# Moving the PSUM columns for the RMSNorm sums of squares into two banks chosen by output unit, with the matching reduction

A Trainium2 kernel in raw Bass, reviewed for correctness before it was run.

## The reference

~~~python
import math, functools
import jax, jax.numpy as jnp
from jax import lax
import numpy as np
D_MODEL = 1024
BATCH = 1
SEQ = 128
DEPTH = 2
DEC_BATCH = 1
DEC_SEQ = 512
PAST_LEN = 128
GRID_W = 64
H_A = 6
DA = 32
V_A = 2 * DA
W_B = 256
CONV_W = 3
H_C = 6
NOPE_C = 64
ROPE_C = 32
QK_C = NOPE_C + ROPE_C
V_C = 64
Q_RANK = 192
KV_RANK = 128
IN_COLS = 2 * H_A * 2 * DA + H_A * V_A + 3 * W_B + Q_RANK + KV_RANK + ROPE_C
MIX_W = H_A * V_A + W_B + H_C * V_C
D_FF = 2816
N_EXPERTS = 8
TOP_K = 2
MOE_FF = 1024
N_DENSE = (DEPTH + 1) // 2
N_MOE = DEPTH // 2
ROPE_THETA = 10000.0
Q_BLOCK = 128
EPS = 1e-6
F32 = jnp.float32
kernel_name = 'hybrid_diffattn_shortconv_mla_denoise_step'
def rmsnorm(x, g):
    xf = x.astype(F32)
    y = xf * lax.rsqrt(jnp.mean(xf * xf, axis=-1, keepdims=True) + EPS)
    return (y * g.astype(F32)).astype(x.dtype)
def split_in(proj):
    sizes = (H_A * 2 * DA, H_A * 2 * DA, H_A * V_A, W_B, W_B, W_B, Q_RANK, KV_RANK, ROPE_C)
    outs = []
    start = 0
    for s in sizes:
        outs.append(proj[..., start:start + s])
        start += s
    return outs
def grid_positions(T):
    t = jnp.arange(T, dtype=jnp.int32)
    return (t // GRID_W).astype(F32), (t % GRID_W).astype(F32)
def axial_rope(x, rows, cols):
    half = x.shape[-1] // 2
    n = half // 2
    inv = jnp.power(ROPE_THETA, -jnp.arange(n, dtype=F32) / n)
    shape = (rows.shape[0],) + (1,) * (x.ndim - 3) + (n,)
    def rot(xh, pos):
        ang = pos[:, None] * inv[None, :]
        cos = jnp.cos(ang).reshape(shape).astype(x.dtype)
        sin = jnp.sin(ang).reshape(shape).astype(x.dtype)
        x1, x2 = xh[..., :n], xh[..., n:]
        return jnp.concatenate([x1 * cos - x2 * sin, x1 * sin + x2 * cos], axis=-1)
    return jnp.concatenate([rot(x[..., :half], rows), rot(x[..., half:], cols)], axis=-1)
def rope_tail(x, rows, cols):
    return jnp.concatenate([x[..., :NOPE_C], axial_rope(x[..., NOPE_C:], rows, cols)], axis=-1)
def sweep_query_blocks(fn, q):
    B, T = q.shape[:2]
    nb = T // Q_BLOCK
    qb = jnp.moveaxis(q.reshape((B, nb, Q_BLOCK) + q.shape[2:]), 1, 0)
    out = jnp.moveaxis(lax.map(fn, qb), 0, 1)
    return out.reshape((B, T) + out.shape[3:])
def diff_attention(q, k, v, lam):
    scale = DA ** -0.5
    def block(qb):
        s = jnp.einsum('bqhcd,bkhcd->bhcqk', qb, k).astype(F32) * scale
        p = jax.nn.softmax(s, axis=-1)
        w = p[:, :, 0] - lam * p[:, :, 1]
        return jnp.einsum('bhqk,bkhe->bqhe', w.astype(v.dtype), v)
    return sweep_query_blocks(block, q)
def softmax_attention(q, k, v):
    scale = QK_C ** -0.5
    def block(qb):
        s = jnp.einsum('bqhd,bkhd->bhqk', qb, k).astype(F32) * scale
        p = jax.nn.softmax(s, axis=-1)
        return jnp.einsum('bhqk,bkhe->bqhe', p.astype(v.dtype), v)
    return sweep_query_blocks(block, q)
def conv3_centred(u, w, b):
    L = u.shape[-2]
    pad = [(0, 0)] * (u.ndim - 2) + [(1, 1), (0, 0)]
    up = jnp.pad(u, pad)
    return up[..., 0:L, :] * w[0] + up[..., 1:L + 1, :] * w[1] + up[..., 2:L + 2, :] * w[2] + b
def mla_keys(ckv_n, k_rope, w_kb, w_vb, knorm_c):
    B, S = ckv_n.shape[:2]
    k_nope = (ckv_n @ w_kb).reshape(B, S, H_C, NOPE_C)
    v = (ckv_n @ w_vb).reshape(B, S, H_C, V_C)
    k_r = jnp.broadcast_to(k_rope[:, :, None, :], (B, S, H_C, ROPE_C))
    k = rmsnorm(jnp.concatenate([k_nope, k_r], axis=-1), knorm_c)
    return k, v
def swiglu(x, wg, wu, wd):
    return (jax.nn.silu(x @ wg) * (x @ wu)) @ wd
def moe_ffn(x, router_w, wg, wu, wd):
    B, T, D = x.shape
    xt = x.reshape(B * T, D)
    logits = (xt @ router_w).astype(F32)
    topv, topi = lax.top_k(logits, TOP_K)
    gates = jax.nn.softmax(topv, axis=-1)
    combine = jnp.sum(jax.nn.one_hot(topi, N_EXPERTS, dtype=F32) * gates[..., None], axis=1).astype(x.dtype)
    out = jnp.zeros_like(xt)
    for e in range(N_EXPERTS):
        out = out + combine[:, e:e + 1] * swiglu(xt, wg[e], wu[e], wd[e])
    return out.reshape(B, T, D)
def token_mixer(h, lw, lam, l_init, ctx):
    B, T, _ = h.shape
    a_q, a_k, a_v, b_b, b_c, b_x, c_q, c_kv, c_kr = split_in(h @ lw['w_in'])
    q_a = rmsnorm(a_q.reshape(B, T, H_A, 2, DA), lw['qnorm_a'])
    k_a = rmsnorm(a_k.reshape(B, T, H_A, 2, DA), lw['knorm_a'])
    v_a = a_v.reshape(B, T, H_A, V_A)
    q_c = rmsnorm((rmsnorm(c_q, lw['norm_qa']) @ lw['w_qb']).reshape(B, T, H_C, QK_C), lw['qnorm_c'])
    ckv_n = rmsnorm(c_kv, lw['norm_kva'])
    k_c, v_c = mla_keys(ckv_n, c_kr, lw['w_kb'], lw['w_vb'], lw['knorm_c'])
    u = b_c * b_x
    if ctx is None:
        state = (k_a, v_a, ckv_n, c_kr)
        ka_all, va_all, kc_all, vc_all = k_a, v_a, k_c, v_c
        conv = conv3_centred(u, lw['conv_w'], lw['conv_b'])
    else:
        state = None
        rows, cols = grid_positions(T)
        q_a = axial_rope(q_a, rows, cols)
        k_a = axial_rope(k_a, rows, cols)
        q_c = rope_tail(q_c, rows, cols)
        k_c = rope_tail(k_c, rows, cols)
        ctx_k, ctx_v, ctx_ckv, ctx_kr = ctx
        kc_ctx, vc_ctx = mla_keys(ctx_ckv, ctx_kr, lw['w_kb'], lw['w_vb'], lw['knorm_c'])
        ka_all = jnp.concatenate([ctx_k, k_a], axis=1)
        va_all = jnp.concatenate([ctx_v, v_a], axis=1)
        kc_all = jnp.concatenate([kc_ctx, k_c], axis=1)
        vc_all = jnp.concatenate([vc_ctx, v_c], axis=1)
        rows_n = T // GRID_W
        conv = conv3_centred(u.reshape(B, rows_n, GRID_W, W_B), lw['conv_w'], lw['conv_b']).reshape(B, T, W_B)
    o_a = diff_attention(q_a, ka_all, va_all, lam)
    o_a = rmsnorm(o_a, lw['subln_a']) * (1.0 - l_init)
    o_c = softmax_attention(q_c, kc_all, vc_all)
    o_b = b_b * conv
    y = jnp.concatenate([o_a.reshape(B, T, H_A * V_A), o_b, o_c.reshape(B, T, H_C * V_C)], axis=-1) @ lw['w_out']
    return y, state
def trunk_layer(x, mod, lw, lam, l_init, ffn, ctx):
    shift1, scale1, gate1, shift2, scale2, gate2 = jnp.split(mod, 6, axis=-1)
    h = rmsnorm(x, lw['norm_mix']) * (1 + scale1) + shift1
    y, state = token_mixer(h, lw, lam, l_init, ctx)
    x = x + gate1 * y
    h = rmsnorm(x, lw['norm_ffn']) * (1 + scale2) + shift2
    x = x + gate2 * ffn(h)
    return x, state
def setup_inputs(seed: int = 0) -> dict:
    key = jax.random.key(seed)
    ks = iter(jax.random.split(key, 64))
    def nrm(shape, scale=1.0):
        return scale * jax.random.normal(next(ks), shape, jnp.float32)
    def gain(shape):
        return 1.0 + 0.05 * nrm(shape)
    s = D_MODEL ** -0.5
    return {
        'x_prompt': nrm((BATCH, SEQ, D_MODEL)),
        'x_sample': nrm((DEC_BATCH, DEC_SEQ, D_MODEL)),
        'cache_diff_k': nrm((DEC_BATCH, DEPTH, PAST_LEN, H_A, 2, DA)),
        'cache_diff_v': nrm((DEC_BATCH, DEPTH, PAST_LEN, H_A, V_A)),
        'cache_mla_ckv': nrm((DEC_BATCH, DEPTH, PAST_LEN, KV_RANK)),
        'cache_mla_krope': nrm((DEC_BATCH, DEPTH, PAST_LEN, ROPE_C)),
        'c': nrm((DEC_BATCH, D_MODEL)),
        'c_ctx': nrm((D_MODEL,)),
        'w_ada': nrm((DEPTH, D_MODEL, 6 * D_MODEL), 0.5 * s),
        'b_ada': nrm((DEPTH, 6 * D_MODEL), 0.02),
        'norm_mix': gain((DEPTH, D_MODEL)),
        'norm_ffn': gain((DEPTH, D_MODEL)),
        'w_in': nrm((DEPTH, D_MODEL, IN_COLS), s),
        'qnorm_a': gain((DEPTH, DA)),
        'knorm_a': gain((DEPTH, DA)),
        'lambda_q1': nrm((DEPTH, DA), 0.1),
        'lambda_k1': nrm((DEPTH, DA), 0.1),
        'lambda_q2': nrm((DEPTH, DA), 0.1),
        'lambda_k2': nrm((DEPTH, DA), 0.1),
        'subln_a': gain((DEPTH, V_A)),
        'conv_w': nrm((DEPTH, CONV_W, W_B), CONV_W ** -0.5),
        'conv_b': nrm((DEPTH, W_B), 0.02),
        'norm_qa': gain((DEPTH, Q_RANK)),
        'w_qb': nrm((DEPTH, Q_RANK, H_C * QK_C), Q_RANK ** -0.5),
        'norm_kva': gain((DEPTH, KV_RANK)),
        'w_kb': nrm((DEPTH, KV_RANK, H_C * NOPE_C), KV_RANK ** -0.5),
        'w_vb': nrm((DEPTH, KV_RANK, H_C * V_C), KV_RANK ** -0.5),
        'qnorm_c': gain((DEPTH, QK_C)),
        'knorm_c': gain((DEPTH, QK_C)),
        'w_out': nrm((DEPTH, MIX_W, D_MODEL), MIX_W ** -0.5),
        'ffn_w_gate': nrm((N_DENSE, D_MODEL, D_FF), s),
        'ffn_w_up': nrm((N_DENSE, D_MODEL, D_FF), s),
        'ffn_w_down': nrm((N_DENSE, D_FF, D_MODEL), D_FF ** -0.5),
        'router_w': nrm((N_MOE, D_MODEL, N_EXPERTS), s),
        'moe_w_gate': nrm((N_MOE, N_EXPERTS, D_MODEL, MOE_FF), s),
        'moe_w_up': nrm((N_MOE, N_EXPERTS, D_MODEL, MOE_FF), s),
        'moe_w_down': nrm((N_MOE, N_EXPERTS, MOE_FF, D_MODEL), MOE_FF ** -0.5),
    }
def reference(x_prompt, x_sample, cache_diff_k, cache_diff_v, cache_mla_ckv, cache_mla_krope, c, c_ctx,
              w_ada, b_ada, norm_mix, norm_ffn, w_in, qnorm_a, knorm_a, lambda_q1, lambda_k1, lambda_q2,
              lambda_k2, subln_a, conv_w, conv_b, norm_qa, w_qb, norm_kva, w_kb, w_vb, qnorm_c, knorm_c,
              w_out, ffn_w_gate, ffn_w_up, ffn_w_down, router_w, moe_w_gate, moe_w_up, moe_w_down):
    xp = x_prompt
    xs = x_sample
    st_k, st_v, st_ckv, st_kr = [], [], [], []
    for l in range(DEPTH):
        lw = {
            'w_in': w_in[l], 'w_out': w_out[l], 'norm_mix': norm_mix[l], 'norm_ffn': norm_ffn[l],
            'qnorm_a': qnorm_a[l], 'knorm_a': knorm_a[l], 'subln_a': subln_a[l],
            'conv_w': conv_w[l], 'conv_b': conv_b[l],
            'norm_qa': norm_qa[l], 'w_qb': w_qb[l], 'norm_kva': norm_kva[l],
            'w_kb': w_kb[l], 'w_vb': w_vb[l], 'qnorm_c': qnorm_c[l], 'knorm_c': knorm_c[l],
        }
        l_init = 0.8 - 0.6 * math.exp(-0.3 * l)
        lam = (jnp.exp(jnp.sum(lambda_q1[l].astype(F32) * lambda_k1[l].astype(F32)))
               - jnp.exp(jnp.sum(lambda_q2[l].astype(F32) * lambda_k2[l].astype(F32))) + l_init)
        i = l // 2
        if l % 2 == 0:
            ffn = functools.partial(swiglu, wg=ffn_w_gate[i], wu=ffn_w_up[i], wd=ffn_w_down[i])
        else:
            ffn = functools.partial(moe_ffn, router_w=router_w[i], wg=moe_w_gate[i], wu=moe_w_up[i], wd=moe_w_down[i])
        mod_ctx = (jax.nn.silu(c_ctx)[None, :] @ w_ada[l] + b_ada[l])[:, None, :]
        mod_lat = (jax.nn.silu(c) @ w_ada[l] + b_ada[l])[:, None, :]
        xp, st = trunk_layer(xp, mod_ctx, lw, lam, l_init, ffn, None)
        st_k.append(st[0])
        st_v.append(st[1])
        st_ckv.append(st[2])
        st_kr.append(st[3])
        ctx = (cache_diff_k[:, l], cache_diff_v[:, l], cache_mla_ckv[:, l], cache_mla_krope[:, l])
        xs, _ = trunk_layer(xs, mod_lat, lw, lam, l_init, ffn, ctx)
    new_diff_k = jnp.stack(st_k, axis=1)
    new_diff_v = jnp.stack(st_v, axis=1)
    new_mla_ckv = jnp.stack(st_ckv, axis=1)
    new_mla_krope = jnp.stack(st_kr, axis=1)
    return (xp, xs, new_diff_k, new_diff_v, new_mla_ckv, new_mla_krope)
_drawn_inputs = setup_inputs
def setup_inputs(seed=0):
    import zlib
    import numpy as np
    out = dict(_drawn_inputs(seed))
    spreads = {}
    factors = {'cache_mla_ckv': 4.728,
     'cache_mla_krope': 8.0,
     'qnorm_a': 8.0,
     'lambda_q1': 8.0,
     'lambda_k1': 7.572,
     'lambda_q2': 8.0,
     'lambda_k2': 5.39,
     'subln_a': 3.91,
     'conv_b': 8.0,
     'norm_qa': 8.0,
     'qnorm_c': 8.0,
     'knorm_c': 8.0}
    for name, (base, spread) in spreads.items():
        noise = np.random.default_rng([zlib.crc32(name.encode()), seed]).standard_normal(out[name].shape)
        drawn = base * np.exp(spread * noise) if base else spread * noise
        out[name] = __import__('jax').numpy.asarray(drawn.astype(out[name].dtype))
    for name, factor in factors.items():
        out[name] = (out[name] * factor).astype(out[name].dtype)
    return out
~~~

## The kernel before

This version failed with a data race:

~~~text
PsumBankConflict: PSUM bank conflict (core 0): DVE READ(PS) and the earlier PE WRITE(PS) both use PSUM bank 6, partitions 0-31, and nothing orders them: the earlier instruction is PE instruction #2264 and engine DVE is only synchronized with PE instructions through #2254. Two engines may not access one 2048-byte PSUM bank within the same 32-partition quadrant at the same time, reads included and whether or not their bytes overlap (here partitions 0-127 on PE and 0-127 on DVE): the bank is one single-ported RAM per partition and the hardware does not arbitrate. On trn2 the NEFF runs to completion and NRT reports TRAINIUM_NC_ERROR_TYPE_PSUM_COLLISION (NRT_EXEC_COMPLETED_WITH_ERR, code 1004), a colliding read can return corrupted data and a colliding Activation or DVE write is mostly dropped; measured for every pairing of a PE write, an Activation read or write and a DVE read or write in one block, clean across quadrants and across banks. Order the two with a semaphore wait, or put them on different banks. (neuron-cc's scheduler fences such pairs, in a pass concourse does not run; Tile serializes the accesses to each PSUM bank.)
Prior Instruction I-12623 :  PE Matmult out=[dt.float32@PS_set+3401:[[4096, 128], [1, 1]]] in=[dt.float32@ones_158_set:[[128, 128], [1, 1]], dt.float32@HM_81_set+1152:[[1280, 128], [1, 128]]] start_tensor_calc=True stop_tensor_calc=True tile_size=(128, 128) tile_position=(0, 0)  update:S[sq_used]++1
[cut]
~~~

Parts that the change does not touch are left out, as marked.

~~~python
import math
from contextlib import ExitStack
import numpy as np
import concourse.bass as bass
from concourse import mybir
P = 128
D_MODEL, KC = 1024, 8
CTX, LAT = 128, 512
TOK = CTX + LAT
NT = TOK // P
HALF = TOK // 2
DEPTH = 2
HEADS = 6
DA, VA_W = 32, 64
NOPE, ROPE_W = 64, 32
QK = NOPE + ROPE_W
Q_RANK, KV_RANK = 192, 128
QR = Q_RANK // 2
A_W = HEADS * 2 * DA
W_B = 256
C_W = Q_RANK + KV_RANK + ROPE_W
IN_COLS = 3 * A_W + 3 * W_B + C_W
B_COL = 3 * A_W
C_COL = B_COL + 3 * W_B
PROJ = [(0, A_W), (A_W, A_W), (C_COL, C_W), (2 * A_W, A_W)]
D_FF, EXPERTS, MOE_FF = 2816, 8, 1024
GRID_W = 64
EPS = 1e-6
KEYS = 5 * P
KT_TILES = 6
RAW_SLOTS = 4
UNIT = 2048
ADA_COLS = 512
HEAD_COLS = 5 * D_MODEL
ADA_BLOCKS = HEAD_COLS // ADA_COLS
N_ADA = 2 * ADA_BLOCKS
MOD_HEAD = HEAD_COLS // P
N_DOTS = DEPTH * 48 - MOD_HEAD
DOT_BUFS = 3
U_CONV, U_QKV, U_LATENT, U_OUT, U_FFN = 0, 3, 11, 12, 16
ROUND = 12
DENSE_ROUNDS = 2
TAIL_FF = D_FF - DENSE_ROUNDS * MOE_FF
TAIL_PAIRS = TAIL_FF // 256
FFN_UNITS = [DENSE_ROUNDS * ROUND + 2 * TAIL_PAIRS + 4, 0]
LAYER_U = [N_ADA, N_ADA + U_FFN + FFN_UNITS[0]]
SMALL_W = HEADS * QK * 2 + 2 * A_W
R_MIX, R_FFN, R_BADA, R_CW, R_CB, R_QA, N_ROWS = 0, 8, 16, 64, 70, 72, 74
G_QA, G_KA, G_SUB, G_KV, G_QC, G_KC, G_W = 0, 32, 64, 128, 256, 352, 448
M_SHIFT1, M_SCALE1, M_GATE1, M_SHIFT2, M_SCALE2, M_GATE2 = 0, 8, 16, 24, 32, 40
NORMS = 26
ITEMS = 2 * HEADS * NT
A_ITEMS = HEADS * NT
SCORES = 3 * HEADS * NT
TURNS = 9 * HEADS
K_SUM, K_ROOT, K_NORM, K_OUT = A_ITEMS + 4, A_ITEMS + 14, A_ITEMS + 16, ITEMS - NT - 1
TILE_ORDER = [1, 2, 3, 4, 0]
TOP_K = 2
X_CHUNKS = {1: 0, 2: 4 + 4 * DENSE_ROUNDS, 3: 8 + 4 * DENSE_ROUNDS}
MT = EXPERTS + (TOP_K * TOK - EXPERTS) // P
SLOTS = MT * P
M_RAW, M_SPLIT = 5, 4
# ... lines 63 to 67 left out
STAGES = stage_order()
FIRST_UNIT = {stage: 4 * i for i, stage in enumerate(STAGES)}
M_UNITS = 4 * len(STAGES)
# ... lines 71 to 82 left out
HT_AT, SILU_AT, AT_AT, OUT_AT = moe_events()
MUL_AT = {FIRST_UNIT["up", i] + 4: i for i in range(MT)}
# ... lines 85 to 119 left out
def trunk_program(nc, I, O):
    f32, f32r = mybir.dt.float32, mybir.dt.float32r
    ALU, ACT, AX = mybir.AluOpType, mybir.ActivationFunctionType, mybir.AxisListType
    nc_base = (nc.sbuf_base + 31) // 32 * 32
    ctx = ExitStack()
    with ctx:
        def at(name, shape, offset, dt=f32):
            return nc.alloc_sbuf_tensor_at(name, shape, dt, offset=nc_base + offset)
        OFF_X, OFF_RAW, OFF_SPLIT, OFF_H = 0, 20480, 53248, 86016
        OFF_R = OFF_H + 40960
        OFF_QC, OFF_E, OFF_OB = OFF_R + 35328, OFF_R + 46848, OFF_R + 62208
        OFF_U = OFF_R + 67328
        OFF_CN = OFF_U + 3200
        OFF_S = OFF_R + 77568
# ... lines 134 to 136 left out
        H = at("H", [P, 2, KC, TOK], OFF_H, f32r)
        MIX = at("MIX", [P, 2, KC, TOK], OFF_H, f32r)
        VC = at("VC", [P, KT_TILES, A_W], OFF_H)
        PT = [at(f"PT{i}", [P, KEYS], OFF_H + 32256 + 2560 * i) for i in range(2)]
        KCn = at("KCn", [P, KT_TILES, HEADS, QK], OFF_H + 18432)
        OFF_CT = OFF_H + 32256
        CQT = [at(f"CQT{i}", [QR, 2, 2, P], OFF_CT + 3072 * i, f32r) for i in range(2)]
        CKT = [at(f"CKT{i}", [P, 2, P], OFF_CT + 3072 * i + 2048, f32r) for i in range(2)]
        rope_c = at("rope_c", [P, HEADS, ROPE_W], OFF_CT + 6144)
        QA = at("QA", [P, NT, A_W], OFF_R)
        KA = at("KA", [P, KT_TILES, A_W], OFF_R + 7680)
        VA = at("VA", [P, KT_TILES, A_W], OFF_R + 16896)
        rope_a = at("rope_a", [P, A_W], OFF_R + 26112)
        QC = at("QC", [P, NT, HEADS, QK], OFF_QC)
        OC = at("OC", [P, NT, HEADS * QK], OFF_QC)[:, :, 0:A_W]
        WL = at("WL", [P, 2, SMALL_W], OFF_E, f32r)
        E = at("E", [P, 3, 2, KEYS], OFF_E)
        CONV = at("CONV", [P, 2, TOK], OFF_OB)
        UU = at("UU", [P, 2, TOK], OFF_U)
        rstdT = at("rstdT", [P, TOK], OFF_U)
        sqn = at("sqn", [P, HEADS * QK], OFF_U)
        CC = at("CC", [P, KV_RANK + ROPE_W], OFF_U + 2560)
        ROWS = at("ROWS", [4, 2, ADA_COLS], OFF_U)
        HM = at("HM", [P, 2, TOK], OFF_U + 5120)
        SQB = at("SQB", [P, NT, A_W], OFF_U)
        SSO, RTO, NTO = (at(n, [P, NT * HEADS], OFF_U + 7680 + 128 * i) for i, n in enumerate(("SSO", "RTO", "NTO")))
        CN = at("CN", [P, NT, C_W], OFF_CN)
        KS = at("KS", [P, KT_TILES, 2, 4, DA], OFF_H + 9216)
        QT = [at(f"QT{s}", [P, 2, TOK], OFF_SPLIT + s * 16384, f32r) for s in range(2)]
        KT = [at(f"KT{s}", [P, 2, KT_TILES * P], OFF_SPLIT + s * 16384 + 5120, f32r) for s in range(2)]
        QS = [at(f"QS{s}", [P, NT, 2, 4, DA], OFF_SPLIT + s * 16384 + 11264) for s in range(2)]
        LT = [at(f"LT{s}", [QK, (NT + KT_TILES) * P], OFF_SPLIT + s * 16384) for s in range(2)]
        ACTB = at("ACTB", [P, 2, KC, TOK], OFF_R, f32r)
        SG = at("SG", [P, 2, TOK], OFF_R + 61440)
        AT = at("AT", [P, 2, TOK], OFF_R + 66560)
        RW = at("RW", [P, KC * EXPERTS], OFF_R + 71680)
        RWS = at("RWS", [P, 2, KC * EXPERTS], OFF_R + 71936, f32r)
        LGT = at("LGT", [EXPERTS, TOK], OFF_R + 67328)
        LG = at("LG", [P, NT, EXPERTS], OFF_R + 72448)
        TOP = at("TOP", [P, NT, 8], OFF_R + 72608)
        IDX = at("IDX", [P, NT, 8], OFF_R + 72768, mybir.dt.uint32)
        IDXF = at("IDXF", [P, NT, 8], OFF_R + 72928)
        GT = at("GT", [P, NT, 4], OFF_R + 73088)
        CB = at("CB", [P, 2, NT, EXPERTS], OFF_R + 73184)
# ... lines 181 to 184 left out
        HT = [at(f"HT{i}", [P, 2, KC, P], 8192 * i, f32r) for i in range(2)]
        MSG = at("MSG", [P, MOE_FF], 16384)
        XTM = at("XTM", [P, NT, D_MODEL], OFF_R)
        HTM = at("HTM", [P, NT, D_MODEL], OFF_R + 20480)
        MACT = at("MACT", [P, MOE_FF], OFF_R + 20480)
        MAT = [at(f"MAT{i}", [P, 2, KC, P], OFF_R + 24576 + 8192 * i, f32r) for i in range(2)]
        GROW = at("GROW", [P, 2, D_MODEL], OFF_R + 40960)
        HIN = [at(f"HIN{i}", [P, D_MODEL], OFF_R + 49152 + 4096 * i) for i in range(2)]
        MOUT = [at(f"MOUT{i}", [P, D_MODEL], OFF_R + 57344 + 4096 * i) for i in range(2)]
        TRI, IDR = at("TRI", [P, P], OFF_R + 65536), at("IDR", [P, P], OFF_R + 66048, f32r)
        THR, TIO = at("THR", [P, EXPERTS, NT], OFF_R + 69888), at("TIO", [P, MT], OFF_R + 70048)
        MC = at("MC", [P, NT + 1, EXPERTS], OFF_R + 73504)
        MM = at("MM", [P, NT, EXPERTS], OFF_R + 73696)
        GE = at("GE", [P, EXPERTS, NT], OFF_R + 73856)
        NTL, CUM, BASE, ONE8 = (at(n, [P, EXPERTS], OFF_R + 74016 + 32 * i)
                                for i, n in enumerate(("NTL", "CUM", "BASE", "ONE8")))
        POS = at("POS", [P, NT, EXPERTS], OFF_R + 74144)
        PR = at("PR", [P, TOP_K, NT, EXPERTS], OFF_R + 74304)
        SL = at("SL", [P, TOP_K * NT], OFF_R + 74624)
        SLI = at("SLI", [P, TOP_K * NT], OFF_R + 74688, mybir.dt.uint32)
        ET, ETF = at("ET", [P, MT, EXPERTS], OFF_R + 74752), at("ETF", [P, MT], OFF_R + 75296)
        ETI = at("ETI", [P, MT], OFF_R + 75392, mybir.dt.int32)
        YLOW, YHIGH = at("YLOW", [P, NT, D_MODEL], OFF_X), at("YHIGH", [P, NT, D_MODEL], OFF_RAW)
        SLG = at("SLG", [P, TOP_K, NT], OFF_R + 75488, mybir.dt.uint32)
        LOWER = at("LOWER", [P, NT], OFF_R + 75552)
        GLH = at("GLH", [P, TOP_K, 2, NT], OFF_R + 75584)
        CROW = at("CROW", [P, 2, D_MODEL], OFF_R + 40960)
        DOTW = [at(f"DOTW{i}", [P, D_MODEL], OFF_R + 49152 + 4096 * i) for i in range(DOT_BUFS)]
        DOTS = at("DOTS", [P, D_MODEL], OFF_R + 71680)
        ZERO = at("ZERO", [P, D_MODEL // 4], OFF_R + 75776)
        HS = nc.dram_tensor("rows_of_slots", (SLOTS, D_MODEL), f32, kind="Internal").ap()
        YS = nc.dram_tensor("outs_of_slots", (SLOTS, D_MODEL), f32, kind="Internal").ap()
        VR = at("VR", [P, DEPTH, P], OFF_R)
        CR = at("CR", [2 * KC, P], OFF_R + 1024)
        LB = at("LB", [P, DEPTH, 4, DA], OFF_R + 1536)
        s_off = [OFF_S]
        def small(name, width, dt=f32):
            t = at(name, [P, width], s_off[0], dt)
            s_off[0] += -(-width * 4 // 32) * 32
            return t
        ident, ones = small("ident", P), small("ones", P)
        MOD = small("MOD", DEPTH * 48 * 2)[:, :].rearrange("p (l m v) -> p l m v", l=DEPTH, v=2)
        GS = small("GS", DEPTH * 2 * KC * 2)[:, :].rearrange("p (l n k v) -> p l n k v", l=DEPTH, n=2, v=2)
        VEC = small("VEC", DEPTH * N_ROWS)[:, :].rearrange("p (l r) -> p l r", l=DEPTH)
        ROPE = small("ROPE", 4 * 64)[:, :].rearrange("p (t s d) -> p t s d", t=4, s=2)
        GR = small("GR", DEPTH * G_W)[:, :].rearrange("p (l g) -> p l g", l=DEPTH)
        CSIL = small("CSIL", 2 * KC)[:, :].rearrange("p (v k) -> p k v", v=2)
        CSPLIT = small("CSPLIT", 4 * KC, f32r)[:, :].rearrange("p (k v) -> p k v", k=KC)
        SEL = small("SEL", 2)[0:4, :]
        LAM, LTMP = small("LAM", DEPTH), small("LTMP", DEPTH * 2)
        SS, SSC = small("SS", 24), small("SSC", 4)
        RT, RTC = small("RT", 24), small("RTC", 4)
        NT_ = small("NT_", 24)
        NM, SM, RC, CNEG = small("NM", 6), small("SM", 6), small("RC", 6), small("CNEG", 3)
        iota8, eps = small("iota8", 8), small("eps", 1)
        XMEAN, XROOT, XTMP = small("XMEAN", NT), small("XROOT", NT), small("XTMP", NT)
        assert nc_base + s_off[0] <= nc.sbuf_usable_end, (nc_base + s_off[0], nc.sbuf_usable_end)
        PS = ctx.enter_context(nc.psum_tensor("PS", [P, 8, 512], f32))
        PSF = PS[:, :, :].rearrange("p b n -> p (b n)")
        XSUM = PS[:, 6, HALF:HALF + KC * NT].rearrange("p (k t) -> p k t", k=KC)
        XRSTD = [PS[:, 4, 0:CTX], PS[:, 5, 0:LAT]]
        names = ("const_ready small_loaded x_loaded x_turned x_stored vec_turned vec_stored silu_c "
                 "x_chunk x_mean x_rstd rstd_out silu_hi silu_lo mod_rows_out mod_turned ada_out mod_ready lam_in lam_summed lam_exp setup_done "
                 "split_hi split_lo unit_used sq_ready sq_used hm_ready h_hi h_lo "
                 "setA_free setB_free proj_ready proj_free "
                 "nsq_ready nsq_used root_ready x_root eps_ready normed roped cache_loaded stores "
                 "ct_turned ct_hi ct_lo lat_ready lat_q lat_k subln_gained "
                 "stacked turned turn_out scored max_ready exp_ready w_ready pt_ready pt_out o_ready o_stored "
                 "subln_sq subln_sum subln_root subln_done mix_turned mix_hi mix_lo conv_hi conv_lo act_ready act_hi act_lo "
                 "router_loaded router_hi router_lo logits_ready logits_out top_ready top_exp gates_ready "
                 "crow_in crow_ready dot_used dots zeroed tables_ready h_rows_ready rows_turned rows_out mask_ready rank_ready slots_ready owners_ready scattered "
                 "pieces_hi pieces_lo piece_used h_turned ht_hi ht_lo silu_out act_mul act_turned at_hi at_lo down_out "
                 "y_low y_done y_out dve act pool iota_ready").split()
        S = {n: ctx.enter_context(nc.semaphore(n)) for n in names}
        raw_ready = [ctx.enter_context(nc.semaphore(f"raw_ready{i}")) for i in range(RAW_SLOTS)]
        piece_ready = [ctx.enter_context(nc.semaphore(f"piece_ready{i}")) for i in range(M_RAW)]
        dot_in = [ctx.enter_context(nc.semaphore(f"dot_in{i}")) for i in range(DOT_BUFS)]
        rows_in = [ctx.enter_context(nc.semaphore(f"rows_in{i}")) for i in range(2)]
        outs_stored = [ctx.enter_context(nc.semaphore(f"outs_stored{i}")) for i in range(2)]
        y_low_in = [ctx.enter_context(nc.semaphore(f"y_low_in{i}")) for i in range(NT)]
        y_in = [ctx.enter_context(nc.semaphore(f"y_in{i}")) for i in range(NT)]
# ... lines 266 to 274 left out
        V_RANGES = [(0, 0, CTX), (1, CTX, TOK)]
        HALVES = [[(0, 0, CTX), (1, CTX, HALF)], [(1, 0, HALF)]]
# ... lines 277 to 281 left out
        def _(sp):
            def free_slot(n, value=None):
                if n < RAW_SLOTS:
                    return
                sp.wait_ge(S["split_lo"], n - RAW_SLOTS + 1 + (0 if value is None else value))
            def load(n, source, kc, cols, value=None):
                free_slot(n, value)
                dst = raw[n % RAW_SLOTS][:, 0:kc * cols].rearrange("p (k c) -> p k c", k=kc)
                sp.dma_start(dst, source).then_inc(raw_ready[n % RAW_SLOTS], 16)
            def chunks(w):
# ... lines 292 to 372 left out
        def _(pool):
            ch = Chain(pool, S["pool"])
            nc.gpsimd.memset(ones[:, :], 1.0).then_inc(S["const_ready"], 1)
            nc.gpsimd.memset(VR[:, :, :], 0.0).then_inc(S["const_ready"], 1)
            ch.then(nc.gpsimd.memset(ident[:, :], 0.0))
# ... lines 378 to 393 left out
            def gain_rope(l, buf, t, groups, d, col, scratch, rotate):
# ... lines 395 to 410 left out
                ch.then(nc.gpsimd.tensor_tensor(tail, tail, cos.unsqueeze(1).broadcast_to([P, groups, ROPE_W]),
                                                ALU.mult))
                nc.gpsimd.tensor_tensor(tail, tail, scratch, ALU.add).then_inc(S["roped"], 1)
            pool.wait_ge(S["setup_done"], 1)
            pool.wait_ge(S["iota_ready"], 8)
# ... lines 416 to 505 left out
            for t in range(NT):
                pool.indirect_dma_start(YLOW[:, t, :], None, YS[0:(MT - 1) * P, :],
                                        bass.IndirectOffsetOnAxis(ap=SLG[:, 0, t:t + 1], axis=0)).then_inc(y_low_in[t], 16)
            pool.wait_ge(outs_stored[(MT - 1) % 2], 16 * ((MT + 1) // 2))
            for t in range(NT):
                pool.indirect_dma_start(YHIGH[:, t, :], None, YS,
                                        bass.IndirectOffsetOnAxis(ap=SLG[:, 1, t:t + 1], axis=0)).then_inc(y_in[t], 16)
        N_ROW_LOADS = 10 * DEPTH + 1
        def unit_width(l, k):
# ... lines 515 to 519 left out
        def mixer_act(A, act, l, base, split_hi, squares, nsq, root, unit_squares):
            act.wait_ge(S["unit_used"], base + 1)
            A.copy(UU[:, :, :].rearrange("p c (h n) -> p (c h) n", h=2), PS[:, 0:4, 0:HALF]).then_inc(S["setA_free"], 1)
            split_hi(base + 2)
            split_hi(base + 3)
# ... lines 525 to 760 left out
        def _(act):
            A = nc.scalar
# ... lines 763 to 804 left out
            nsq = [0]
            def square(q, kc):
                if kc >= 2:
                    act.wait_ge(S["sq_used"], q * KC + kc - 1)
                A.activation(HM[:, kc % 2, :], xT[:, kc, :], ACT.Square).then_inc(S["sq_ready"], 1)
            def unit_squares(q, j, u):
                act.wait_ge(S["x_chunk"], X_CHUNKS[q] + j + 1)
# ... lines 812 to 827 left out
            for l in range(DEPTH):
                base = LAYER_U[l]
                for norm in range(2):
# ... lines 831 to 840 left out
                    for kc in range(KC):
                        act.wait_ge(S["hm_ready"], q * KC + kc + 1)
                        for v, a, b in V_RANGES:
                            sh = MOD[:, l, (M_SHIFT1, M_SHIFT2)[norm] + kc, v:v + 1]
# ... lines 845 to 852 left out
        def mixer_dve(V, dve, ch, l, base, split_lo, sums, finish, refine, nsq):
# ... lines 854 to 897 left out
            for k in range(-2, ITEMS + 1):
                if k + 2 < ITEMS:
                    j = k + 2
                    for c in range(comps_of(j)):
# ... lines 902 to 906 left out
                        else:
                            src, ax = PS[:, bank, 0:P], AX.X
                        V.tensor_reduce(NM[:, m:m + 1], src, op=ALU.max, axis=ax, negate=True).then_inc(
                            S["max_ready"], 1)
                if 0 <= k + 1 < ITEMS:
# ... lines 912 to 918 left out
                    if n == 2:
                        ch.then(V.tensor_scalar(CNEG[:, j % 3:j % 3 + 1], RC[:, m + 1:m + 2], SM[:, m:m + 1],
                                                LAM[:, l:l + 1], ALU.mult, ALU.mult))
                        V.scalar_tensor_tensor(out=E[:, j % 3, 0, 0:cols], in0=E[:, j % 3, 1, 0:cols],
                                               scalar=CNEG[:, j % 3:j % 3 + 1], in1=E[:, j % 3, 0, 0:cols],
                                               op0=ALU.mult, op1=ALU.add).then_inc(S["w_ready"], 1)
                if k >= 1:
                    j = k - 1
# ... lines 927 to 931 left out
                if 0 <= k - K_SUM < 2 * NT and (k - K_SUM) % 2 == 0:
# ... lines 933 to 936 left out
                    if t == NT - 1:
                        V.tensor_scalar(SSO[:, :], SSO[:, :], 1.0 / VA_W, EPS, ALU.mult, ALU.add).then_inc(
                            S["subln_sum"], 1)
                if 0 <= k - K_NORM < NT:
# ... lines 941 to 962 left out
        def moe_dve(V, dve, ch):
            dve.wait_ge(S["iota_ready"], 8)
            dve.wait_ge(S["logits_ready"], 1)
            V.tensor_copy(LGT[:, :].rearrange("p (h n) -> p h n", h=2), PS[0:EXPERTS, 2:4, 0:HALF]).then_inc(
                S["logits_out"], 1)
            V.tensor_copy(IDR[:, :], ident[:, :]).then_inc(S["tables_ready"], 1)
# ... lines 969 to 1010 left out
            dve.wait_ge(S["top_exp"], 1)
            ch.then(V.tensor_scalar(GT[:, :, 2:3], GT[:, :, 1:2], 1.0, None, ALU.add))
            ch.then(V.reciprocal(GT[:, :, 2:3], GT[:, :, 2:3]))
            ch.then(V.tensor_tensor(GT[:, :, 3:4], GT[:, :, 2:3], GT[:, :, 1:2], ALU.mult))
# ... lines 1015 to 1022 left out
            ch.then(ins)
            V.tensor_tensor(GLH[:, 0, :, :], GLH[:, 0, :, :], GLH[:, 1, :, :], ALU.add).then_inc(S["gates_ready"], 1)
            def ht_lo(tile):
                dve.wait_ge(S["ht_hi"], tile + 1)
# ... lines 1027 to 1058 left out
            for i, (rows, came, done) in enumerate(((YLOW, y_low_in, "y_low"), (YHIGH, y_in, "y_done"))):
                for t in range(NT):
# ... lines 1061 to 1064 left out
                    ch.then(V.scalar_tensor_tensor(out=y, in0=y, scalar=GLH[:, 0, i, t:t + 1],
                                                   in1=GROW[:, int(t > 0), :], op0=ALU.mult, op1=ALU.mult))
                    V.tensor_tensor(XTM[:, t, :], XTM[:, t, :], y, ALU.add).then_inc(S[done], 1)
        def ffn_dve(V, dve, ch, l, base, split_lo, gated_add, dots):
            rounds, tail = layer_rounds(l)
            acts0 = 0 if l == 0 else 4 * DENSE_ROUNDS + TAIL_PAIRS
            def round_(r, u0, pairs, extra, ahead):
                d_pairs, d_u = extra
                n_units = 2 * pairs + 4
                for k in range(n_units):
                    if k < 2 * pairs:
                        j = k // 2
                        if k % 2:
# ... lines 1078 to 1080 left out
                            sg = SG[:, :, :].rearrange("p c (h n) -> p (c h) n", h=2)
                            V.tensor_tensor(at_, sg, PS[:, 4:8, 0:HALF], ALU.mult).then_inc(set_free[1], 1)
                            dve.wait_ge(set_free[1], sets(u0 + k, r, 1) + 1)
                            dve.wait_ge(S["act_hi"], acts0 + j + 1 + d_pairs)
# ... lines 1085 to 1100 left out
        def _(dve):
            V = nc.vector
# ... lines 1103 to 1127 left out
            ch.then(V.tensor_tensor(LB[:, :, 0:4:2, :], LB[:, :, 0:4:2, :], LB[:, :, 1:4:2, :], ALU.mult))
            V.tensor_reduce(LTMP[:, :].rearrange("p (l i) -> p l i", l=DEPTH), LB[:, :, 0:4:2, :], op=ALU.add,
                            axis=AX.X).then_inc(S["lam_summed"], 1)
            for l in range(DEPTH):
                l_init = 0.8 - 0.6 * math.exp(-0.3 * l)
# ... lines 1133 to 1135 left out
            for l in range(DEPTH):
                l_init = 0.8 - 0.6 * math.exp(-0.3 * l)
                ch.then(V.tensor_tensor(LAM[:, l:l + 1], LTMP[:, 2 * l + 1:2 * l + 2], LTMP[:, 2 * l:2 * l + 1],
                                        ALU.subtract))
                ins = V.tensor_scalar(LAM[:, l:l + 1], LAM[:, l:l + 1], float(-l_init), None, ALU.add)
            ins.then_inc(S["setup_done"], 1)
            def modulation_out(l, b, bb):
                dve.wait_ge(S["mod_turned"], b + 1)
                bias = VEC[:, l, bass.ds(R_BADA + 4 * b, 4)].unsqueeze(2).broadcast_to([P, 4, 2])
                V.tensor_tensor(MOD[:, l, bass.ds(4 * b, 4), :], PS[:, 6 + bb, 0:8].rearrange("p (m v) -> p m v", v=2),
                                bias, ALU.add).then_inc(S["ada_out"], 1)
            V.tensor_tensor(SEL[:, :], ident[0:4, 0:2], ident[0:4, 2:4], ALU.add).then_inc(S["silu_lo"], 1)
            dve.wait_ge(S["silu_hi"], 1)
            V.tensor_tensor(CSPLIT[:, :, 2:4], CSIL, CSPLIT[:, :, 0:2].bitcast(f32), ALU.subtract).then_inc(
# ... lines 1150 to 1165 left out
            def gains(l):
                for norm, m in ((0, M_SCALE1), (1, M_SCALE2)):
                    ch.then(V.tensor_scalar(GS[:, l, norm, :, :], MOD[:, l, m:m + KC, :], 1.0, None, ALU.add))
                    first = (R_MIX, R_FFN)[norm]
                    g = VEC[:, l, first:first + KC].unsqueeze(2).broadcast_to([P, KC, 2])
                    V.tensor_tensor(GS[:, l, norm, :, :], GS[:, l, norm, :, :], g, ALU.mult).then_inc(S["mod_ready"], 1)
            def dots(first, end):
                for n in range(first, end):
# ... lines 1174 to 1186 left out
                    if m == 47:
                        dve.wait_ge(S["dot_used"], n + 1)
                        c = MOD_HEAD if l == 0 else 0
                        bias = VEC[:, l, R_BADA + c:R_BADA + 48].unsqueeze(2).broadcast_to([P, 48 - c, 2])
                        ch.then(V.tensor_tensor(MOD[:, l, c:48, :], MOD[:, l, c:48, :], bias, ALU.add))
                        if l:
                            gains(l)
# ... lines 1194 to 1199 left out
            def refine(r, root_, mean, tmp, done=None):
                ch.then(V.reciprocal(r, root_))
                ch.then(V.tensor_tensor(tmp, r, r, ALU.mult))
                ch.then(V.scalar_tensor_tensor(out=tmp, in0=tmp, scalar=-0.5, in1=mean, op0=ALU.mult, op1=ALU.mult))
                ins = V.scalar_tensor_tensor(out=r, in0=tmp, scalar=1.5, in1=r, op0=ALU.add, op1=ALU.mult)
                if done is None:
                    ch.then(ins)
# ... lines 1207 to 1209 left out
            def sums(g, d, former=None):
# ... lines 1211 to 1215 left out
                s_ = SS[:, 12 * m:12 * m + g]
                ch.then(V.tensor_reduce(s_, sqn[:, 0:g * d].rearrange("p (g d) -> p g d", g=g), op=ALU.add, axis=AX.X))
                V.tensor_scalar(s_, s_, 1.0 / d, EPS, ALU.mult, ALU.add).then_inc(S["nsq_used"], 1)
                nroot[0] += 1
            def finish(x):
# ... lines 1221 to 1224 left out
                r = RT[:, 12 * m:12 * m + g]
                refine(r, r, SS[:, 12 * m:12 * m + g], NT_[:, 12 * m:12 * m + g])
                return V.tensor_tensor(x, x, r.unsqueeze(2).broadcast_to([P, g, d]), ALU.mult)
            def gated_add(l, gate, u, chunks):
                for c in range(2):
                    for hf in range(2):
                        for v, a, b in HALVES[hf]:
                            k = chunks + c
                            x = xT[:, k, hf * HALF + a:hf * HALF + b]
                            ins = V.scalar_tensor_tensor(out=x, in0=PS[:, 4 * (u % 2) + 2 * c + hf, a:b],
                                                         scalar=MOD[:, l, gate + k, v:v + 1], in1=x,
                                                         op0=ALU.mult, op1=ALU.add)
                    ins.then_inc(set_free[u % 2] if c else S["x_chunk"], 1)
            for l in range(DEPTH):
                base = LAYER_U[l]
                for norm in range(2):
                    q = 2 * l + norm
                    dve.wait_ge(S["sq_used"], (q + 1) * KC)
                    ch.then(V.tensor_reduce(XTMP[:, :], XSUM.rearrange("p k t -> p t k"), op=ALU.add, axis=AX.X))
                    V.tensor_scalar(XMEAN[:, :], XTMP[:, :], 1.0 / D_MODEL, EPS, ALU.mult, ALU.add).then_inc(S["x_mean"], 1)
                    dve.wait_ge(S["x_root"], q + 1)
                    refine(XROOT[:, :], XROOT[:, :], XMEAN[:, :], XTMP[:, :], S["x_rstd"])
                    if q == 3:
                        dve.wait_ge(S["router_hi"], 1)
                        V.tensor_tensor(RWS[:, 1, :], RW[:, :], RWS[:, 0, :].bitcast(f32), ALU.subtract).then_inc(
                            S["router_lo"], 1)
                    dve.wait_ge(S["rstd_out"], q + 1)
                    for kc in range(KC + 1):
                        if kc < KC:
                            if kc >= 2:
                                dve.wait_ge(S["h_lo"], q * KC + kc - 1)
                            for v, a, b in V_RANGES:
                                ins = V.scalar_tensor_tensor(out=HM[:, kc % 2, a:b], in0=xT[:, kc, a:b],
                                                             scalar=GS[:, l, norm, kc, v:v + 1], in1=XRSTD[v],
                                                             op0=ALU.mult, op1=ALU.mult)
                            ins.then_inc(S["hm_ready"], 1)
                        if kc:
                            k = kc - 1
                            dve.wait_ge(S["hm_ready"], q * KC + k + 1)
                            dve.wait_ge(S["h_hi"], q * KC + k + 1)
                            for v, a, b in V_RANGES:
                                sh = MOD[:, l, (M_SHIFT1, M_SHIFT2)[norm] + k, v:v + 1]
                                ins = V.scalar_tensor_tensor(out=H[:, 1, k, a:b], in0=HM[:, k % 2, a:b], scalar=sh,
                                                             in1=H[:, 0, k, a:b].bitcast(f32), op0=ALU.add,
                                                             op1=ALU.subtract)
                            ins.then_inc(S["h_lo"], 1)
                    if norm == 0:
# ... lines 1272 to 1274 left out
                        uu = UU[:, :, :].rearrange("p c (h n) -> p (c h) n", h=2)
                        V.tensor_tensor(uu, uu, PS[:, 4:8, 0:HALF], ALU.mult).then_inc(set_free[1], 1)
                        dve.wait_ge(set_free[1], products_before(base, 1) + 1)
                        split_lo(base + 3)
                        for c in range(2):
                            tap = [VEC[:, l, R_CW + 2 * w + c:R_CW + 2 * w + c + 1] for w in range(3)]
                            ch.then(V.tensor_scalar(CONV[:, c, :], UU[:, c, :], tap[1],
                                                    VEC[:, l, R_CB + c:R_CB + c + 1], ALU.mult, ALU.add))
                            for a, b, w in ((0, CTX, CTX), (CTX, TOK, GRID_W)):
                                src = UU[:, c, a:b].rearrange("p (r w) -> p r w", w=w)
                                dst = CONV[:, c, a:b].rearrange("p (r w) -> p r w", w=w)
                                ch.then(V.scalar_tensor_tensor(out=dst[:, :, 1:w], in0=src[:, :, 0:w - 1], scalar=tap[0],
                                                               in1=dst[:, :, 1:w], op0=ALU.mult, op1=ALU.add))
                                ch.then(V.scalar_tensor_tensor(out=dst[:, :, 0:w - 1], in0=src[:, :, 1:w],
                                                               scalar=tap[2], in1=dst[:, :, 0:w - 1], op0=ALU.mult,
                                                               op1=ALU.add))
                        dve.wait_ge(S["unit_used"], base + 3)
                        cv = CONV[:, :, :].rearrange("p c (h n) -> p (c h) n", h=2)
                        V.tensor_tensor(cv, cv, PS[:, 0:4, 0:HALF], ALU.mult).then_inc(set_free[0], 1)
                        split_lo(base + 4)
                        mixer_dve(V, dve, ch, l, base, split_lo, sums, finish, refine, nsq)
# ... lines 1296 to 1305 left out
        def mixer_pe(T, pe, l, base, turn, product, h_ready, x_sums):
# ... lines 1307 to 1312 left out
            for g in range(4):
                w_ = PROJ[g][1]
                for half in range(2):
                    u = base + U_QKV + 2 * g + half
                    pe.wait_ge(S["split_lo"], u + 1)
                    W = split[u % 2][:, :, 0:4 * w_].rearrange("p s (k n) -> p s k n", k=4)
# ... lines 1319 to 1382 left out
            def score(j, c):
# ... lines 1384 to 1387 left out
                if j % NT == 0 and c == 0:
                    pe.wait_ge(S["turn_out"], l * TURNS + groups_before(h + 1))
                width = HALF if t else P
                for hf in range(2 if t else 1):
                    first = P + hf * HALF if t else 0
                    if h < HEADS:
                        q, k_ = QT[s][:, c, t * P:(t + 1) * P], KT[s][:, c, first:first + width]
# ... lines 1395 to 1455 left out
        def moe_pe(T, pe, turn, h_ready):
            pe.wait_ge(S["router_lo"], 1)
            for k in range(KC):
                h_ready(k)
                for a, w in ((0, 0), (1, 0), (0, 1)):
                    for hf in range(2):
                        ins = T.matmul(PS[0:EXPERTS, 2 + hf, 0:HALF], RWS[:, w, k * EXPERTS:(k + 1) * EXPERTS],
                                       H[:, a, k, hf * HALF:(hf + 1) * HALF], start=(k == 0 and a == 0 and w == 0),
                                       stop=(k == KC - 1 and w == 1))
            ins.then_inc(S["logits_ready"], 1)
# ... lines 1466 to 1489 left out
            T.matmul(PS[:, 1, 0:NT * EXPERTS], TRI[:, :], MM[:, :, :].rearrange("p t e -> p (t e)"), start=True, stop=False)
            T.matmul(PS[:, 1, 0:NT * EXPERTS], ones[:, :], MC[:, 0:NT, :].rearrange("p t e -> p (t e)"), start=False,
                     stop=True)
            T.matmul(PS[:, 1, 64:64 + EXPERTS], ones[:, :], MC[:, NT, :], start=True, stop=True).then_inc(
                S["rank_ready"], 1)
            for g in range(2 * NT):
# ... lines 1496 to 1525 left out
            def piece(n):
# ... lines 1527 to 1541 left out
                W, A = msplit[n % M_SPLIT], (MAT if kind == "down" else HT)[tile % 2]
# ... lines 1543 to 1566 left out
                    pe.wait_ge(set_free[u % 2], free if r is None else r * (ROUND // 2) + free)
                    ready = {0: h_ready, 2 * pairs: act_ready}.get(k)
                    product(u, KC if k < 2 * pairs else kd, H if k < 2 * pairs else ACTB, r, ready)
                    if last and k > 2 * pairs:
                        for c in range(2):
                            x_sums(2 * l + 2, 2 * (k - 2 * pairs) - 2 + c)
            u0 = base + U_FFN
            with pe.Fori(0, rounds) as r:
                round_(r, u0, 4, KC, r * 4)
            round_(None, u0 + rounds * ROUND, tail, TAIL_FF // P, rounds * 4, last=True)
        @block.tensor
        def _(pe):
            T = nc.tensor
            def turn(out, in_):
                return T.transpose(out, in_, ident[0:in_.shape[0], 0:in_.shape[0]])
            def x_sums(q, kc):
                pe.wait_ge(S["sq_ready"], q * KC + kc + 1)
                for t in range(NT):
                    ins = T.matmul(XSUM[:, kc, t:t + 1], HM[:, kc % 2, t * P:(t + 1) * P], ones[:, 0:1],
                                   start=True, stop=True)
                ins.then_inc(S["sq_used"], 1)
            def product(u, k_chunks, A, r=None, ready=None):
                pe.wait_ge(S["split_lo"], u + 1 + (0 if r is None else r * ROUND))
                W = split[u % 2][:, :, 0:k_chunks * 256].rearrange("p s (k n) -> p s k n", k=k_chunks)
                for k in range(k_chunks):
                    if ready is not None:
                        ready(k)
                    for c in range(2):
                        for w, a in ((0, 0), (0, 1), (1, 0)):
                            for hf in range(2):
                                ins = T.matmul(PS[:, 4 * (u % 2) + 2 * c + hf, 0:HALF],
                                               W[:, w, k, c * P:(c + 1) * P], A[:, a, k, hf * HALF:(hf + 1) * HALF],
                                               start=(k == 0 and w == 0 and a == 0),
                                               stop=(k == k_chunks - 1 and w == 1))
                ins.then_inc(S["unit_used"], 1)
            pe.wait_ge(S["const_ready"], 3)
            pe.wait_ge(S["x_loaded"], 16 * NT)
            for i in range(2 * NT):
                if i >= 2:
                    pe.wait_ge(S["x_stored"], i - 1)
                for k in range(4):
                    kc = 4 * (i % 2) + k
                    ins = turn(PS[:, i % 2, k * P:(k + 1) * P], xn[:, i // 2, kc * P:(kc + 1) * P])
                ins.then_inc(S["x_turned"], 1)
            pe.wait_ge(S["small_loaded"], 16 * (2 + 6 * DEPTH))
# ... lines 1612 to 1615 left out
            def modulation(i, first):
                for s in range(RAW_SLOTS):
                    bb, half = s // 2, s % 2
                    pe.wait_ge(S["split_lo"], s + 1 + i * RAW_SLOTS)
                    W = split[half][:, :, :].rearrange("p a (k n) -> p a k n", k=KC // 2)
# ... lines 1621 to 1638 left out
            for l in range(DEPTH):
                base = LAYER_U[l]
                for norm in range(2):
                    q = 2 * l + norm
                    for kc in range(0 if q == 0 else KC - 2, KC):
                        x_sums(q, kc)
                    pe.wait_ge(S["x_rstd"], q + 1)
                    for t in range(NT):
# ... lines 1647 to 1657 left out
_INPUTS = ["x_prompt", "x_sample", "cache_diff_k", "cache_diff_v", "cache_mla_ckv", "cache_mla_krope", "c", "c_ctx",
# ... lines 1659 to 1662 left out
_OUTPUTS = [("y_prompt", (1, CTX, D_MODEL)), ("y_sample", (1, LAT, D_MODEL)),
# ... lines 1664 to 1685 left out
def kernel(**inputs):
# ... lines 1687 to 1690 left out
    for name, a in laid_out(inputs).items():
        a = np.ascontiguousarray(a)
        arrays["in_" + name] = a
        I[name] = nc.dram_tensor("in_" + name, a.shape, mybir.dt.from_np(a.dtype), kind="ExternalInput").ap()
    table = rope_table()
    arrays["in_rope"] = table
    I["rope"] = nc.dram_tensor("in_rope", table.shape, mybir.dt.float32, kind="ExternalInput").ap()
    for name, shape in _OUTPUTS:
        O[name] = nc.dram_tensor("out_" + name, shape, mybir.dt.float32, kind="ExternalOutput").ap()
# ... lines 1700 to 1703 left out
~~~

## The change

The version before kept all forty sums in bank 6, which VectorE was reading for the next unit. The sums now live in the spare columns of banks 3 and 7, and each chunk's sums go into the bank set of the unit that produced the chunk, so that VectorE's read of the next unit is in the other set.

~~~diff
--- before.py
+++ after.py
@@ -240,9 +240,9 @@
         XMEAN, XROOT, XTMP = small("XMEAN", NT), small("XROOT", NT), small("XTMP", NT)
         assert nc_base + s_off[0] <= nc.sbuf_usable_end, (nc_base + s_off[0], nc.sbuf_usable_end)
         PS = ctx.enter_context(nc.psum_tensor("PS", [P, 8, 512], f32))
         PSF = PS[:, :, :].rearrange("p b n -> p (b n)")
-        XSUM = PS[:, 6, HALF:HALF + KC * NT].rearrange("p (k t) -> p k t", k=KC)
+        XSUM = PS[:, 3:8:4, HALF:HALF + KC // 2 * NT].rearrange("p b (k t) -> p b k t", t=NT)
         XRSTD = [PS[:, 4, 0:CTX], PS[:, 5, 0:LAT]]
         names = ("const_ready small_loaded x_loaded x_turned x_stored vec_turned vec_stored silu_c "
                  "x_chunk x_mean x_rstd rstd_out silu_hi silu_lo mod_rows_out mod_turned ada_out mod_ready lam_in lam_summed lam_exp setup_done "
                  "split_hi split_lo unit_used sq_ready sq_used hm_ready h_hi h_lo "
@@ -1239,9 +1239,9 @@
                 base = LAYER_U[l]
                 for norm in range(2):
                     q = 2 * l + norm
                     dve.wait_ge(S["sq_used"], (q + 1) * KC)
-                    ch.then(V.tensor_reduce(XTMP[:, :], XSUM.rearrange("p k t -> p t k"), op=ALU.add, axis=AX.X))
+                    ch.then(V.tensor_reduce(XTMP[:, :], XSUM.rearrange("p b k t -> p t b k"), op=ALU.add, axis=AX.XY))
                     V.tensor_scalar(XMEAN[:, :], XTMP[:, :], 1.0 / D_MODEL, EPS, ALU.mult, ALU.add).then_inc(S["x_mean"], 1)
                     dve.wait_ge(S["x_root"], q + 1)
                     refine(XROOT[:, :], XROOT[:, :], XMEAN[:, :], XTMP[:, :], S["x_rstd"])
                     if q == 3:
@@ -1581,9 +1581,9 @@
                 return T.transpose(out, in_, ident[0:in_.shape[0], 0:in_.shape[0]])
             def x_sums(q, kc):
                 pe.wait_ge(S["sq_ready"], q * KC + kc + 1)
                 for t in range(NT):
-                    ins = T.matmul(XSUM[:, kc, t:t + 1], HM[:, kc % 2, t * P:(t + 1) * P], ones[:, 0:1],
+                    ins = T.matmul(XSUM[:, kc // 2 % 2, 2 * (kc // 4) + kc % 2, t:t + 1], HM[:, kc % 2, t * P:(t + 1) * P], ones[:, 0:1],
                                    start=True, stop=True)
                 ins.then_inc(S["sq_used"], 1)
             def product(u, k_chunks, A, r=None, ready=None):
                 pe.wait_ge(S["split_lo"], u + 1 + (0 if r is None else r * ROUND))
~~~

## The check

The check is the build for the chip, then a run in the instruction-level simulator with its race detector on. The run must end, and the outputs must be finite and agree with the reference within bounds. The ways it can end:

A. it passes
B. a data race: two accesses to the same memory (SBUF, PSUM or DRAM) that nothing orders, a PSUM bank conflict among them
C. a semaphore race: a wait that different increments can meet, or an increment or clear that is not ordered with a wait and can change what the wait sees
D. deadlock or hang: instructions wait on each other for ever, whether the build finds the cycle, the simulator stops, or the run times out
E. NaN or inf turns up in an output or on the way
F. wrong values: finite, but they differ from the reference by more than the check allows
G. a read of memory that was never written or still holds another tile's data, or an access out of bounds
H. the build refuses the kernel: no space, an operand or instruction that the hardware rules do not allow, or a check of the builder such as low-precision accumulation
I. the chip stops the program with an error

## The review, before the run

**Layout and indices.** `PS[:, 3:8:4, HALF:HALF + KC // 2 * NT]` selects banks 3 and 7, columns 320 to 339, inside the 512-column bank and clear of the product columns 0 to 319. The index `kc // 2 % 2, 2 * (kc // 4) + kc % 2` sends chunks 0, 1, 4, 5 to bank 3, slots 0 to 3, and chunks 2, 3, 6, 7 to bank 7, slots 0 to 3. All eight (bank, slot) pairs are distinct. The reduction `"p b k t -> p t b k"` over `AX.XY` leaves five values, matching `XTMP`. Stepped slices already occur (`0:4:2`). Safe.

**Accumulation bits.** Each sum is one matmul with `start=True, stop=True`. The Trainium skill's PSUM page says such a start clears the bits, not the data, over the bank. `x_sums` runs between whole products, so no accumulation is open in bank 3 or 7. Sums stored earlier survive a later product's start. Safe.

**Read of the sums.** `dve.wait_ge(S["sq_used"], (q + 1) * KC)` covers all eight chunks. PE next writes `XRSTD` (banks 4 and 5) after `x_rstd`, which follows the reduction on DVE. Safe.

**The old conflict.** PE runs product u(j+1), then `x_sums` for unit j's two chunks. `unit_used` is posted before the sums, so DVE's read of unit j+1 is not ordered with them. `LAYER_U[0] + U_OUT` is 32, so unit j uses set j % 2. The sums now sit in unit j's own set and no longer meet the reads of unit j+1. The read of unit j+2 waits for a product that PE issues after the sums. That pair is closed.

**Unit j's own evacuation: least trust.** `gated_add` reads bank `4 * (u % 2) + 2 * c + hf`. For c = 1, hf = 1 that is bank 3 when j is even and bank 7 when j is odd: exactly the bank that now receives unit j's sums. The increments are `ins.then_inc(set_free[u % 2] if c else S["x_chunk"], 1)`, so `x_chunk` is posted after c = 0, before banks 2 and 3 (or 6 and 7) are read.

ACT's `unit_squares` begins with `act.wait_ge(S["x_chunk"], X_CHUNKS[q] + j + 1)`, which counts only the c = 0 half of unit j. Square 2j can then post `sq_ready`, and PE's `x_sums(q, 2j)` waits only for that.

Take q = 1, j = 0. PE has passed `split_lo` for unit 33, the free count for set 1 and `sq_ready` ≥ 9. The visible pattern splits unit u+2 after unit u is evacuated, so `split_lo` for unit 33 does not cover unit 32. The count of set 1 that unit 33 needs was posted before unit 32 was evacuated, so it does not cover that evacuation. `sq_ready` carries only c = 0 of unit 32. Nothing visible orders DVE's read of bank 3 (c = 1, hf = 1) before PE's write of chunk 0's sums into bank 3. PE waits for set 0 only before the product of unit 34, after these sums.

Elapsed time usually separates them, because a 96-matmul product lies between, but the detector asks for an ordering.

Chunk 2j+1 presumably waits for `set_free` through the argument `u`, so it is safe. Banks 0/4 or 1/5, read in the c = 0 half, would have been ordered by `x_chunk`. One escape would be an omitted `set_free` wait before the first square, which would make `x_chunk` pointless.

**Start of the kernel.** `modulation_out` reads banks 6 and 7 on DVE, and q = 0 now writes bank 7. The old version wrote bank 6 here and got past it, which suggests a wait on `ada_out`, but the lines are omitted. If that wait covers only earlier blocks, it is another bank conflict.

**Semaphore counts.** The change alters no increment and no wait. `X_CHUNKS` of 0, 12 and 16 matches one increment per output unit. No new deadlock.

**Numerics.** Only the summation order changes.

Chances: A 0.13, B 0.80, C 0.01, D 0.01, E 0.01, F 0.02, G 0.01, H 0.01, I 0.00.

Forecast: B

## The result

The version failed with a data race.

~~~text
PsumBankConflict: PSUM bank conflict (core 0): PE WRITE(PS) and the earlier DVE READ(PS) both use PSUM bank 3, partitions 0-31, and nothing orders them: the earlier instruction is DVE instruction #620 and engine PE is only synchronized with DVE instructions through #617. Two engines may not access one 2048-byte PSUM bank within the same 32-partition quadrant at the same time, reads included and whether or not their bytes overlap (here partitions 0-127 on DVE and 0-127 on PE): the bank is one single-ported RAM per partition and the hardware does not arbitrate. On trn2 the NEFF runs to completion and NRT reports TRAINIUM_NC_ERROR_TYPE_PSUM_COLLISION (NRT_EXEC_COMPLETED_WITH_ERR, code 1004), a colliding read can return corrupted data and a colliding Activation or DVE write is mostly dropped; measured for every pairing of a PE write, an Activation read or write and a DVE read or write in one block, clean across quadrants and across banks. Order the two with a semaphore wait, or put them on different banks. (neuron-cc's scheduler fences such pairs, in a pass concourse does not run; Tile serializes the accesses to each PSUM bank.)
Prior Instruction I-7435 : DVE TensorScalarPtr out=[dt.float32@xT_49_set+960:[[5120, 128], [1, 320]]] in=[dt.float32@PS_set+1536:[[4096, 128], [1, 320]], dt.float32@MOD_159_set+35:[[192, 128], [1, 1]], dt.float32@xT_49_set+960:[[5120, 128], [1, 320]]] op0=AluOpType.mult reverse0=False op1=AluOpType.add reverse1=False apply_transpose=False is_tensor_scalar_addr=False is_scalar_tensor_tensor=True is_tensor_tensor_scan=False negate_second_output=False  update:S[setA_free]++1
Current Instruction I-12613 :  PE Matmult wait:S[sq_ready]>=9 out=[dt.float32@PS_set+1856:[[4096, 128], [1, 1]]] in=[dt.float32@ones_158_set:[[128, 128], [1, 1]], dt.float32@HM_81_set:[[1280, 128], [1, 128]]] start_tensor_calc=True stop_tensor_calc=True tile_size=(128, 128) tile_position=(0, 0) 
~~~

## The repair

A later version passed the same check. Against the failing version:

~~~diff
--- before.py
+++ after.py
@@ -235,19 +235,19 @@
         SS, SSC = small("SS", 24), small("SSC", 4)
         RT, RTC = small("RT", 24), small("RTC", 4)
         NT_ = small("NT_", 24)
         NM, SM, RC, CNEG = small("NM", 6), small("SM", 6), small("RC", 6), small("CNEG", 3)
         iota8, eps = small("iota8", 8), small("eps", 1)
         XMEAN, XROOT, XTMP = small("XMEAN", NT), small("XROOT", NT), small("XTMP", NT)
         assert nc_base + s_off[0] <= nc.sbuf_usable_end, (nc_base + s_off[0], nc.sbuf_usable_end)
         PS = ctx.enter_context(nc.psum_tensor("PS", [P, 8, 512], f32))
         PSF = PS[:, :, :].rearrange("p b n -> p (b n)")
-        XSUM = PS[:, 3:8:4, HALF:HALF + KC // 2 * NT].rearrange("p b (k t) -> p b k t", t=NT)
+        XSUM = PS[:, 0:8:2, HALF:HALF + 2 * NT].rearrange("p b (k t) -> p b k t", t=NT)
         XRSTD = [PS[:, 4, 0:CTX], PS[:, 5, 0:LAT]]
         names = ("const_ready small_loaded x_loaded x_turned x_stored vec_turned vec_stored silu_c "
                  "x_chunk x_mean x_rstd rstd_out silu_hi silu_lo mod_rows_out mod_turned ada_out mod_ready lam_in lam_summed lam_exp setup_done "
                  "split_hi split_lo unit_used sq_ready sq_used hm_ready h_hi h_lo "
                  "setA_free setB_free proj_ready proj_free "
                  "nsq_ready nsq_used root_ready x_root eps_ready normed roped cache_loaded stores "
                  "ct_turned ct_hi ct_lo lat_ready lat_q lat_k subln_gained "
                  "stacked turned turn_out scored max_ready exp_ready w_ready pt_ready pt_out o_ready o_stored "
                  "subln_sq subln_sum subln_root subln_done mix_turned mix_hi mix_lo conv_hi conv_lo act_ready act_hi act_lo "
@@ -1576,19 +1576,19 @@
             round_(None, u0 + rounds * ROUND, tail, TAIL_FF // P, rounds * 4, last=True)
         @block.tensor
         def _(pe):
             T = nc.tensor
             def turn(out, in_):
                 return T.transpose(out, in_, ident[0:in_.shape[0], 0:in_.shape[0]])
             def x_sums(q, kc):
                 pe.wait_ge(S["sq_ready"], q * KC + kc + 1)
                 for t in range(NT):
-                    ins = T.matmul(XSUM[:, kc // 2 % 2, 2 * (kc // 4) + kc % 2, t:t + 1], HM[:, kc % 2, t * P:(t + 1) * P], ones[:, 0:1],
+                    ins = T.matmul(XSUM[:, kc % 4, kc // 4, t:t + 1], HM[:, kc % 2, t * P:(t + 1) * P], ones[:, 0:1],
                                    start=True, stop=True)
                 ins.then_inc(S["sq_used"], 1)
             def product(u, k_chunks, A, r=None, ready=None):
                 pe.wait_ge(S["split_lo"], u + 1 + (0 if r is None else r * ROUND))
                 W = split[u % 2][:, :, 0:k_chunks * 256].rearrange("p s (k n) -> p s k n", k=k_chunks)
                 for k in range(k_chunks):
                     if ready is not None:
                         ready(k)
                     for c in range(2):
~~~

## Which parts matter

Each of these was run through the same check:

- only the part of the repair at lines 244 to 244 (from `XSUM = PS[:, 3:8:4, HALF:HALF + KC // 2 * NT].rearrange("p b (k t) -> `) of the failing version: was refused by the build ("IndexError: index 2 for dimension 2 is out of range [0, 2) for [128, 4, 2, 5]. Note bass does not support negative indexing. /   line 1700, in kernel: trunk_program(nc, I, O) /   line 1577, in trunk_program: @block.tensor")
- only the part of the repair at lines 1585 to 1585 (from `ins = T.matmul(XSUM[:, kc // 2 % 2, 2 * (kc // 4) + kc % 2, t:t + 1], `) of the failing version: was refused by the build ("IndexError: index 2 for dimension 1 is out of range [0, 2) for [128, 2, 4, 5]. Note bass does not support negative indexing. /   line 1700, in kernel: trunk_program(nc, I, O) /   line 1577, in trunk_program: @block.tensor")

## Why

**The two instructions.** The prior instruction reads `PS_set+1536`, which is 3 × 512, so bank 3 from column 0. It writes `xT_49_set+960`, which is chunk 1 (640) plus 320, the second half. The scalar at `MOD_159_set+35` is layer 0, row 17, v = 1, and 17 is `M_GATE1 + 1`. This is therefore `gated_add` for the first output unit, unit 32, at c = 1, hf = 1. That instruction posts `setA_free`.

The current instruction writes `PS_set+1856`, which is bank 3, column 320. It waits for `sq_ready` ≥ 9, so q = 1 and kc = 0. It is the first matmul of `x_sums(1, 0)`.

**What orders them.** `gated_add` posts

`ins.then_inc(set_free[u % 2] if c else S["x_chunk"], 1)`

so `x_chunk` follows the c = 0 group, and the set's free count follows the c = 1 group. ACT's `unit_squares` starts with `act.wait_ge(S["x_chunk"], X_CHUNKS[q] + j + 1)`. The square posts `sq_ready`, and PE waits only for that. Chunk 0's sums are thus ordered after the c = 0 reads, of banks 0 and 1, and after nothing later.

The instruction numbers agree. Each c issues three DVE instructions, because `HALVES` has two ranges in the first half and one in the second. If #617 is the one that posts `x_chunk`, then #618 and #619 read bank 2 and #620 reads bank 3. The tool says that PE is synchronised through #617 and that the unordered read is #620.

**The faulty line.** In `x_sums`, `kc // 2 % 2` selects bank 3 or 7 by unit and ignores c. Chunks 0 and 4 go to bank 3, and chunks 2 and 6 to bank 7. Those are the c = 1, hf = 1 banks of the same unit, which DVE has yet to read when `x_chunk` is posted. Odd chunks land in the same banks without harm: their square reads an `xT` chunk that the c = 1 group writes, so it must follow that group.

The change aimed at the opposite pair. In the version before, chunk 1's sums in bank 6 met DVE's read of the next unit. Moving the sums to the unit's own set leaves that set's reads as the remaining danger.

**The repair.** `XSUM` becomes banks 0, 2, 4 and 6, indexed `kc % 4, kc // 4`. Chunk 2j + c then sits in bank 4 · (j % 2) + 2c, the hf = 0 bank from which that same chunk was evacuated. Chunk 0's sums go to bank 0, read at #615 and #616 before `x_chunk`. Chunk 1's go to bank 2, read at #618 and #619, before the chunk's last write to `xT`.

Reads of the next unit are in the other set. Reads of the unit after that wait for a product that PE issues later than the sums. The write now follows the read through semaphores that already existed, so this is a cure. It does not hide the pair from the checker.

**The parts.** Either line alone is refused by the build with an `IndexError`. The new shape is [128, 4, 2, 5] and the old index reaches 2 in a dimension of 2; the reverse fails likewise. The two lines are one change. The reduction line is untouched, and its pattern fits both shapes.

**What is not settled.** The failing run stopped at chunk 0's first sum, so it does not itself show that the earlier bank 6 conflict was gone. The passing repair does, for its own layout. The rest of `unit_squares` is left out. Banks 1, 3, 5 and 7 chosen by the same rule, each chunk in its own hf = 1 bank, should be ordered against `gated_add` as well (not run); their earlier users before the q = 0 sums are partly in lines left out.

## On a chip

Yes, it can do harm: by the Trainium skill's PSUM page, a PE write and a VectorE read of one bank in one quadrant at the same time raise PSUM_COLLISION (status 1004), and the colliding read can return wrong data, which here would go into `xT`. Whether the two overlap in time on a chip is not shown; no run here measured it.

## The review in hindsight

The review was right, and its example, q = 1 and j = 0, is the pair the tool reported. The deciding step was to place two facts side by side. For c = 1, hf = 1 the bank read is "exactly the bank that now receives unit j's sums". And `x_chunk` "is posted after c = 0, before banks 2 and 3 (or 6 and 7) are read".

Following `x_chunk` to `sq_ready` to `x_sums` then showed what PE knew when it wrote. The review also said that banks 0/4 or 1/5 would have been ordered by `x_chunk`; the repair uses 0 and 4 for the even chunks.

Its second worry, `modulation_out` reading bank 7 before the q = 0 sums, did not come about. The run had passed those sums, which stand earlier in PE's code, when it stopped. The review had marked that place as resting on omitted lines. No real flaw.

## What to carry to other kernels

When spare columns of a PSUM bank are borrowed, list every read and write of that bank by another engine, including the evacuation of the unit that the borrowed data comes from. Conflicts go by bank and quadrant, so disjoint columns give no protection. Where an evacuation posts one semaphore part-way and another at the end, work out which banks each one covers. Then check that every earlier access to the chosen bank by another engine is covered by the increment that the writer actually depends on, and that the next such access is ordered after the write.
